# A change to a kernel

A Trainium2 kernel in Tile. Each change is traced through the code before it is run; then its result is given, and at the end why.

## The inputs

From the reference program:

~~~python
D_MODEL = 1024
BATCH = 1
SEQ = 2048
DEPTH = 1
HEAD_DIM = 64
N_Q_HEADS = 8
N_KV_HEADS = 2
GQ = N_Q_HEADS // N_KV_HEADS
WINDOW = 128
BLOCK = 128
ROPE_THETA = 10000.0
D_A = N_Q_HEADS * HEAD_DIM
D_KV = N_KV_HEADS * HEAD_DIM
CHUNK = 128
N_GROUPS = 4
D_B = D_MODEL // 2
GROUP_W = D_B // N_GROUPS
EPS = 1e-6
NEG = -1e30
SPLIT_SIZES = [D_A, D_KV, D_KV, D_A,
               D_B, D_B, D_B,
               2 * D_MODEL]
SPLIT_IDX = [int(s) for s in np.cumsum(SPLIT_SIZES)[:-1]]
D_IN = int(sum(SPLIT_SIZES))
kernel_name = "hybrid_swa_sink_gmlp_gated_block"
_drawn_inputs = setup_inputs
def setup_inputs(seed: int = 0) -> dict:
    key = jax.random.key(seed)
    ks = jax.random.split(key, 18)
    f32 = jnp.float32
    nrm = lambda k, shape, s: jax.random.normal(k, shape, f32) * s
    x = jax.random.normal(ks[0], (BATCH, SEQ, D_MODEL), f32)
    c = jax.random.normal(ks[1], (BATCH, D_MODEL), f32)
    positions = jnp.broadcast_to(jnp.arange(SEQ, dtype=jnp.int32), (BATCH, SEQ))
    return {
        "x": x,
        "c": c,
        "positions": positions,
        "w_ada": nrm(ks[2], (DEPTH, D_MODEL, 3 * D_MODEL), 0.5 * D_MODEL ** -0.5),
        "b_ada": nrm(ks[3], (DEPTH, 3 * D_MODEL), 0.02),
        "g_pre": 1.0 + nrm(ks[4], (DEPTH, D_MODEL), 0.05),
        "g_post": 1.0 + nrm(ks[5], (DEPTH, D_MODEL), 0.05),
        "w_in": nrm(ks[6], (DEPTH, D_MODEL, D_IN), D_MODEL ** -0.5),
        "sinks": nrm(ks[7], (DEPTH, N_Q_HEADS), 1.0),
        "ln_v_g": 1.0 + nrm(ks[8], (DEPTH, D_B), 0.05),
        "ln_v_b": nrm(ks[9], (DEPTH, D_B), 0.02),
        "w_s": nrm(ks[10], (DEPTH, N_GROUPS, CHUNK, CHUNK), CHUNK ** -0.5),
        "b_s": 1.0 + nrm(ks[11], (DEPTH, N_GROUPS, CHUNK), 0.1),
        "w_proj_a": nrm(ks[12], (DEPTH, D_A, D_MODEL), D_A ** -0.5),
        "w_proj_b": nrm(ks[13], (DEPTH, D_B, D_MODEL), D_B ** -0.5),
        "w_out": nrm(ks[14], (DEPTH, D_MODEL, D_MODEL), D_MODEL ** -0.5),
    }
def setup_inputs(seed=0):
    import zlib
    import numpy as np
    out = dict(_drawn_inputs(seed))
    spreads = {}
    factors = {'g_post': 3.502, 'sinks': 37.504, 'ln_v_g': 8.0, 'ln_v_b': 35.317, 'b_s': 2.746}
    for name, (base, spread) in spreads.items():
        noise = np.random.default_rng([zlib.crc32(name.encode()), seed]).standard_normal(out[name].shape)
        drawn = base * np.exp(spread * noise) if base else spread * noise
        out[name] = __import__('jax').numpy.asarray(drawn.astype(out[name].dtype))
    for name, factor in factors.items():
        out[name] = (out[name] * factor).astype(out[name].dtype)
    return out
~~~

## The kernel

This version passes the check below.

~~~python
import math
from contextlib import ExitStack
import concourse.bass as bass
import concourse.tile as tile
from concourse import mybir
from concourse._compat import with_exitstack
F32 = mybir.dt.float32
F32R = mybir.dt.float32r
I32 = mybir.dt.int32
AF = mybir.ActivationFunctionType
ALU = mybir.AluOpType
AX = mybir.AxisListType
P = 128
D = 1024
KT = D // P
SEQ = 2048
TG = 512
NG = SEQ // TG
TT = TG // P
NEG = -1e30
EPS = 1e-6
SM = 0.125
MAGIC = 12582912.0
C_C, C_BSH, C_BSC, C_GPRE, C_LNG, C_LNB, C_INV, C_SGN = 0, 8, 16, 24, 32, 36, 40, 41
NCOL = 42
def _pieces(v, bits):
    hi = round(v * 2.0**bits) / 2.0**bits
    return hi, v - hi
TWO_PI = 2.0 * math.pi
D1 = math.remainder(2.0**22, TWO_PI)
D0 = math.remainder(2.0**12, TWO_PI)
D1A, D1B = _pieces(D1, 11)
D0A, D0B = _pieces(D0, 11)
P1, P2 = _pieces(TWO_PI, 11)
@with_exitstack
def hybrid_block(ctx: ExitStack, tc: tile.TileContext, xt, x, wss, wgate, wB, wA, wF, wP, wO,
                 colc, rowc, bs, sinks, ws, pos, consts, mcp, out):
    nc = tc.nc
    act, dve, pool, pe = nc.scalar, nc.vector, nc.gpsimd, nc.tensor
    cp = ctx.enter_context(tc.tile_pool(name="cp", bufs=1))
    wp = ctx.enter_context(tc.tile_pool(name="wp", bufs=3))
    hp = ctx.enter_context(tc.tile_pool(name="hp", bufs=16))
    sp = ctx.enter_context(tc.tile_pool(name="sp", bufs=8))
    tp = ctx.enter_context(tc.tile_pool(name="tp", bufs=4))
    xp = ctx.enter_context(tc.tile_pool(name="xp", bufs=2))
    mp = ctx.enter_context(tc.tile_pool(name="mp", bufs=4))
    ps = ctx.enter_context(tc.tile_pool(name="ps", bufs=6, space=bass.MemoryType.PSUM))
    pS = ctx.enter_context(tc.tile_pool(name="pS", bufs=1, space=bass.MemoryType.PSUM))
    uid = [0]
    def nm(s):
        uid[0] += 1
        return f"{s}_{uid[0]}"
    def const(shape, name, dt=F32):
        return cp.tile(shape, dt, tag=name, name=name)
    def big(tag, dt=F32):
        pl = hp if tag == "h" else (tp if tag in ("u", "z", "t") else sp)
        return pl.tile([P, TG], dt, tag=tag, name=nm(tag))
    def small(n, tag):
        return mp.tile([P, n], F32, tag=tag, name=nm(tag))
    def bank():
        return ps.tile([P, 512], F32, tag="g", name=nm("g"))
    col = const([P, NCOL], "col")
    nc.sync.dma_start(col, colc)
    x_t = {}
    def load_x(g, tt):
        t = xp.tile([P, D], F32, tag="x", name=nm("x"))
        nc.sync.dma_start(t, x[g * TT + tt])
        return t
    cst = const([P, 3 * P], "cst")
    nc.scalar.dma_start(cst, consts)
    ident, mC, mP = cst[:, 0:P], cst[:, P : 2 * P], cst[:, 2 * P : 3 * P]
    mcpt = const([P, P], "mcpt", I32)
    nc.scalar.dma_start(mcpt, mcp)
    snk = const([P, 16], "snk")
    nc.scalar.dma_start(snk, sinks.broadcast_to([P, 16]))
    ones = const([P, P], "ones")
    dve.memset(ones, 1.0)
    nhalf = const([P, 4], "nhalf")
    dve.memset(nhalf, -0.5)
    neg = const([P, 1], "neg")
    pool.memset(neg, NEG)
    snk8 = const([P, 16], "snk8")
    dve.tensor_scalar(out=snk8, in0=snk, scalar1=1.0 / SM, scalar2=None, op0=ALU.mult)
    def pow_rstd(dst, src, scale):
        n = src.shape[1]
        v = small(n, "pw")
        pool.tensor_scalar(out=v, in0=src, scalar1=scale, scalar2=EPS, op0=ALU.mult, op1=ALU.add)
        pool.tensor_tensor(out=dst, in0=v, in1=nhalf[:, :n], op=ALU.pow)
    blocks = []
    for g in range(NG):
        blocks += [(wB[kt], 768) for kt in range(KT)]
        for hf in range(2):
            blocks += [(wA[hf][:, a * 320 : b * 320], (b - a) * 320) for a, b in ((0, 3), (3, 6), (6, 8))]
        n = 0
        for _ in range(11):
            blocks.append((wF[n], D))
            n += 1
        for j in range(KT):
            blocks += [(wF[n], D), (wF[n + 1], D), (wP[j], D)]
            n += 2
        blocks += [(wO[hf, kp], D) for hf in range(2) for kp in range(4)]
    raws, convs = {}, {}
    st = {"fetch": 0, "conv": 0, "get": 0}
    def w_fetch():
        i = st["fetch"]
        if i >= len(blocks):
            return
        src, n = blocks[i]
        r = wp.tile([P, D], F32, tag="wr", name=nm("wr"))
        nc.sync.dma_start(r[:, :n], src)
        raws[i] = r
        st["fetch"] += 1
    def w_conv():
        i = st["conv"]
        if i >= len(blocks):
            return
        n = blocks[i][1]
        r = raws.pop(i)
        hi = wp.tile([P, D], F32R, tag="wh", name=nm("wh"))
        lo = wp.tile([P, D], F32R, tag="wl", name=nm("wl"))
        act.copy(hi[:, :n], r[:, :n])
        dve.tensor_tensor(out=lo[:, :n], in0=r[:, :n], in1=hi[:, :n].bitcast(F32), op=ALU.subtract)
        convs[i] = (hi, lo)
        st["conv"] += 1
    def w_get():
        i = st["get"]
        while st["fetch"] < min(len(blocks), i + 5):
            if st["fetch"] >= st["conv"] + 3:
                w_conv()
            w_fetch()
        while st["conv"] < min(len(blocks), i + 3):
            w_conv()
        st["get"] += 1
        return convs.pop(i)
    def mm3(o, a, b, first, last):
        pe.matmul(o, a[0], b[0], start=first, stop=False)
        pe.matmul(o, a[0], b[1], start=False, stop=False)
        pe.matmul(o, a[1], b[0], start=False, stop=last)
    def split(src, dst_h, dst_l):
        act.copy(dst_h, src)
        dve.tensor_tensor(out=dst_l, in0=src, in1=dst_h.bitcast(F32), op=ALU.subtract)
    A = const([P, KT], "A")
    SH = const([P, KT], "SH")
    def h_stats(g):
        ss = small(TT, "ss")
        for tt in range(TT):
            xt_ = load_x(g, tt)
            act.activation(out=xt_, in_=xt_, func=AF.Square, accum_out=ss[:, tt : tt + 1])
        rs = small(TT, "rs")
        pow_rstd(rs, ss, 1.0 / D)
        rb = bank()
        for tt in range(TT):
            pe.matmul(rb[:, tt * P : (tt + 1) * P], rs[:, tt : tt + 1].broadcast_to([P, P]), ident,
                      start=True, stop=True)
        rbs = big("t")
        act.copy(rbs, rb)
        return rbs
    def h_load(g, kt):
        t = big("z")
        nc.sync.dma_start(t, xt[g, kt])
        return t
    def h_tile(kt, xk, rbs):
        dve.scalar_tensor_tensor(out=xk, in0=xk, scalar=A[:, kt : kt + 1], in1=rbs, op0=ALU.mult, op1=ALU.mult)
        hi = big("h", F32R)
        lo = big("h", F32R)
        act.activation(out=hi, in_=xk, func=AF.Identity, bias=SH[:, kt : kt + 1], scale=1.0)
        dve.scalar_tensor_tensor(out=lo, in0=xk, scalar=SH[:, kt : kt + 1], in1=hi.bitcast(F32),
                                 op0=ALU.add, op1=ALU.subtract)
        return hi, lo
    th = small(KT, "cth")
    cact = const([P, KT], "cact")
    act.activation(out=th, in_=col[:, C_C : C_C + KT], func=AF.Tanh, scale=0.5)
    dve.scalar_tensor_tensor(out=cact, in0=th, scalar=1.0, in1=col[:, C_C : C_C + KT], op0=ALU.add, op1=ALU.mult)
    dve.tensor_scalar(out=cact, in0=cact, scalar1=0.5, scalar2=None, op0=ALU.mult)
    rbs0 = h_stats(0)
    h_cur = []
    adatags = ("ya", "yb", "mA", "mB")
    for kt in range(KT):
        xk = h_load(0, kt)
        acc = tp.tile([P, 2 * P], F32, tag="acc", name=nm("acc"), bufs=2)
        for q in range(4):
            w = big(adatags[(kt * 4 + q) % 4])
            nc.sync.dma_start(w, wss[kt][:, q * 512 : (q + 1) * 512])
            for e in range(2):
                kk = 2 * q + e
                src = w[:, e * 256 : (e + 1) * 256]
                sc = cact[:, kk : kk + 1]
                if kk == 0:
                    dve.tensor_scalar(out=acc, in0=src, scalar1=sc, scalar2=None, op0=ALU.mult)
                else:
                    dve.scalar_tensor_tensor(out=acc, in0=src, scalar=sc, in1=acc, op0=ALU.mult, op1=ALU.add)
        pa = pS.tile([P, 2, 512], F32, tag="s", name=nm("s"))
        pe.matmul(pa[:, 0, 0:2], acc[:, 0:P], ones[:, 0:2], start=True, stop=True)
        pe.matmul(pa[:, 0, 2:4], acc[:, P : 2 * P], ones[:, 0:2], start=True, stop=True)
        dve.tensor_scalar(out=SH[:, kt : kt + 1], in0=pa[:, 0, 0:1], scalar1=col[:, C_BSH + kt : C_BSH + kt + 1],
                          scalar2=None, op0=ALU.add)
        dve.tensor_scalar(out=A[:, kt : kt + 1], in0=pa[:, 0, 2:3], scalar1=col[:, C_BSC + kt : C_BSC + kt + 1],
                          scalar2=1.0, op0=ALU.add, op1=ALU.add)
        dve.tensor_tensor(out=A[:, kt : kt + 1], in0=A[:, kt : kt + 1], in1=col[:, C_GPRE + kt : C_GPRE + kt + 1],
                          op=ALU.mult)
        h_cur.append(h_tile(kt, xk, rbs0))
        if kt < 2:
            w_fetch()
    kst = [[const([P, 5 * P], f"k{kv}{s}", F32R) for s in range(2)] for kv in range(2)]
    V = const([P, 5, P], "V")
    dve.memset(V[:, 0, :], 0.0)
    zz = tp.tile([P, P], F32, tag="acc", name=nm("acc"), bufs=2)
    pool.memset(zz, 0.0)
    for kv in range(2):
        for s in range(2):
            act.copy(kst[kv][s][:, 0:P], zz)
    vn = const([P, TT, 512], "vn")
    wT = const([P, 4, P], "wT")
    Tt = const([P, 4, P], "Tt")
    gg = const([P, D], "gg")
    cosT = const([P, TG], "cosT")
    sinT = const([P, TG], "sinT")
    Ct = const([P, TG], "Ct")
    St = const([P, TG], "St")
    def setup_rope():
        pi_ = sp.tile([P, TG], I32, tag="ya", name=nm("ya"))
        for g in range(NG):
            nc.gpsimd.dma_start(pi_[32 * g : 32 * (g + 1), :], pos[g : g + 1, :].broadcast_to([32, TG]))
        a, n1, r, n0, s = big("ya"), big("ya"), big("ya"), big("ya"), big("ya")
        def tsc(o, i, s1, op0, s2=None, op1=None):
            if op1 is None:
                dve.tensor_scalar(out=o, in0=i, scalar1=s1, scalar2=None, op0=op0)
            else:
                dve.tensor_scalar(out=o, in0=i, scalar1=s1, scalar2=s2, op0=op0, op1=op1)
        def stt(o, i, sc, i1):
            dve.scalar_tensor_tensor(out=o, in0=i, scalar=sc, in1=i1, op0=ALU.mult, op1=ALU.add)
        dve.tensor_copy(a, pi_)
        tsc(a, a, col[:, C_INV : C_INV + 1], ALU.mult)
        tsc(n1, a, 2.0**-22, ALU.mult, MAGIC, ALU.add)
        tsc(n1, n1, -MAGIC, ALU.add)
        stt(r, n1, -(2.0**22), a)
        tsc(n0, r, 2.0**-12, ALU.mult, MAGIC, ALU.add)
        tsc(n0, n0, -MAGIC, ALU.add)
        stt(r, n0, -(2.0**12), r)
        tsc(a, r, MAGIC * 2.0**-11, ALU.add)
        tsc(a, a, -MAGIC * 2.0**-11, ALU.add)
        dve.tensor_tensor(out=r, in0=r, in1=a, op=ALU.subtract)
        stt(s, n1, D1A, a)
        stt(s, n0, D0A, s)
        stt(r, n1, D1B, r)
        stt(r, n0, D0B, r)
        dve.tensor_tensor(out=a, in0=s, in1=r, op=ALU.add)
        tsc(a, a, 1.0 / TWO_PI, ALU.mult, MAGIC, ALU.add)
        tsc(a, a, -MAGIC, ALU.add)
        stt(s, a, -P1, s)
        stt(r, a, -P2, r)
        dve.tensor_tensor(out=r, in0=s, in1=r, op=ALU.add)
        tsc(r, r, 3.1415925, ALU.min, -3.1415925, ALU.max)
        act.activation(out=sinT, in_=r, func=AF.Sin)
        tsc(a, r, -1.0, ALU.mult)
        dve.tensor_tensor(out=a, in0=a, in1=r, op=ALU.max)
        tsc(a, a, -1.0, ALU.mult, math.pi / 2, ALU.add)
        act.activation(out=cosT, in_=a, func=AF.Sin)
    def load_rope(g):
        for r in range(4):
            nc.gpsimd.dma_start(Ct[32 * r : 32 * (r + 1), :], cosT[32 * g : 32 * (g + 1), :])
            nc.gpsimd.dma_start(St[32 * r : 32 * (r + 1), :], sinT[32 * g : 32 * (g + 1), :])
    def setup_sgu():
        nc.gpsimd.dma_start(wT, ws)
        pool.affine_select(out=wT, in_=wT, pattern=[[0, 4], [1, P]], compare_op=ALU.is_ge, fill=0.0,
                           base=0, channel_multiplier=-1)
        rw = bank()
        pe.matmul(rw, ones, wT.rearrange("p g t -> p (g t)"), start=True, stop=True)
        nc.gpsimd.dma_start(Tt.rearrange("p g t -> p (g t)"), bs.broadcast_to([P, 512]))
        for g in range(4):
            dve.scalar_tensor_tensor(out=Tt[:, g, :], in0=rw[:, g * P : (g + 1) * P],
                                     scalar=col[:, C_LNB + g : C_LNB + g + 1], in1=Tt[:, g, :],
                                     op0=ALU.mult, op1=ALU.add)
    def setup_gate():
        for i in range(16):
            kk, hf = i // 2, i % 2
            w = big("mB")
            nc.sync.dma_start(w, wgate[kk][:, hf * 512 : (hf + 1) * 512])
            o = gg[:, hf * 512 : (hf + 1) * 512]
            if kk == 0:
                dve.tensor_scalar(out=o, in0=w, scalar1=cact[:, 0:1], scalar2=None, op0=ALU.mult)
            else:
                dve.scalar_tensor_tensor(out=o, in0=w, scalar=cact[:, kk : kk + 1], in1=o, op0=ALU.mult, op1=ALU.add)
        bg = xp.tile([P, D], F32, tag="x", name=nm("x"))
        gp = xp.tile([P, D], F32, tag="x", name=nm("x"))
        nc.gpsimd.dma_start(bg, rowc[0:1, :].broadcast_to([P, D]))
        nc.gpsimd.dma_start(gp, rowc[1:2, :].broadcast_to([P, D]))
        for hf in range(2):
            o = gg[:, hf * 512 : (hf + 1) * 512]
            b = bank()
            pe.matmul(b, ones, o, start=True, stop=True)
            dve.tensor_tensor(out=o, in0=b, in1=bg[:, hf * 512 : (hf + 1) * 512], op=ALU.add)
            dve.tensor_tensor(out=o, in0=o, in1=gp[:, hf * 512 : (hf + 1) * 512], op=ALU.mult)
    def feat_unit(h, mid=None):
        hi, lo = w_get()
        b = bank()
        for kt in range(KT):
            sl = slice(kt * P, (kt + 1) * P)
            mm3(b, (hi[:, sl], lo[:, sl]), h[kt], kt == 0, kt == KT - 1)
            if mid is not None and kt == KT // 2 - 1:
                mid()
        return b
    def silu2(b, dst):
        t = big("t")
        act.activation(out=t, in_=b, func=AF.Tanh, scale=0.5)
        dve.scalar_tensor_tensor(out=dst, in0=t, scalar=1.0, in1=b, op0=ALU.add, op1=ALU.mult)
    def rope(raw, rot):
        dve.tensor_tensor(out=raw, in0=raw, in1=Ct, op=ALU.mult)
        dve.scalar_tensor_tensor(out=rot, in0=rot, scalar=col[:, C_SGN : C_SGN + 1], in1=St, op0=ALU.mult, op1=ALU.mult)
        dve.tensor_tensor(out=raw, in0=raw, in1=rot, op=ALU.add)
    def rotate(raw):
        rot = big("yb")
        for r in range(4):
            s = r ^ 1
            nc.gpsimd.dma_start(rot[32 * r : 32 * (r + 1), :], raw[32 * s : 32 * (s + 1), :])
        return rot
    def group(g, h):
        load_rope(g)
        if g > 0:
            for kv in range(2):
                for s in range(2):
                    act.copy(kst[kv][s][:, 0:P], kst[kv][s][:, 4 * P : 5 * P].bitcast(F32))
            act.copy(V[:, 0, :], V[:, 4, :])
        accs = [bank() for _ in range(6)]
        for kt in range(KT):
            hi, lo = w_get()
            for i in range(6):
                sl = slice(i * P, (i + 1) * P)
                mm3(accs[i], (hi[:, sl], lo[:, sl]), h[kt], kt == 0, kt == KT - 1)
        raws_ = []
        for i in range(5):
            r = big("ya")
            if i % 2 == 0:
                act.copy(r, accs[i])
            else:
                dve.tensor_copy(r, accs[i])
            raws_.append((r, rotate(r)))
        u = [big("u")]
        act.activation(out=u[0], in_=accs[5], func=AF.Gelu)
        va = []
        for hf in range(2):
            acc = [bank() for _ in range(TT)]
            va.append(acc)
            kt = 0
            for n in (3, 3, 2):
                hi, lo = w_get()
                for i in range(n):
                    sl = slice(i * 320, (i + 1) * 320)
                    for tt in range(TT):
                        ts_ = slice(tt * P, (tt + 1) * P)
                        mm3(acc[tt][:, 0:320], (h[kt][0][:, ts_], h[kt][1][:, ts_]), (hi[:, sl], lo[:, sl]),
                            kt == 0, kt == KT - 1)
                    kt += 1
                if hf == 0 and kt == 3:
                    qst = []
                    for i, (r, rot) in enumerate(raws_):
                        rope(r, rot)
                        if i == 0:
                            ks = slice(P, 5 * P)
                            for kv in range(2):
                                src = r[64 * kv : 64 * (kv + 1), :]
                                own = slice(64 * kv, 64 * (kv + 1))
                                oth = slice(64 * (1 - kv), 64 * (2 - kv))
                                act.copy(kst[kv][0][own, ks], src)
                                act.copy(kst[kv][0][oth, ks], src)
                                hs = kst[kv][0][own, ks].bitcast(F32)
                                dve.tensor_tensor(out=kst[kv][1][own, ks], in0=src, in1=hs, op=ALU.subtract)
                                dve.tensor_tensor(out=kst[kv][1][oth, ks], in0=src, in1=hs, op=ALU.subtract)
                        else:
                            pair = []
                            for kv in range(2):
                                q = big("mA", F32R)
                                src = r[64 * kv : 64 * (kv + 1), :]
                                own = slice(64 * kv, 64 * (kv + 1))
                                oth = slice(64 * (1 - kv), 64 * (2 - kv))
                                act.copy(q[own, :], src)
                                dve.tensor_tensor(out=q[oth, :], in0=src, in1=q[own, :].bitcast(F32), op=ALU.subtract)
                                pair.append(q)
                            qst.append(pair)
            for tt in range(TT):
                if hf == 0:
                    act.activation(out=vn[:, tt, 0:320], in_=acc[tt][:, 0:320], func=AF.Gelu)
                else:
                    act.activation(out=vn[:, tt, 320:512], in_=acc[tt][:, 0:192], func=AF.Gelu)
                    dve.tensor_copy(V[:, tt + 1, :], acc[tt][:, 192:320])
        mv = small(2 * TT, "mv")
        for tt in range(TT):
            bst = small(6, "bst")
            dve.bn_stats(out=bst, in_=vn[:, tt, :])
            dve.bn_aggr(out=mv[:, 2 * tt : 2 * tt + 2], in_=bst)
        rv = small(TT, "rv")
        pow_rstd(rv, mv.rearrange("p (t two) -> p t two", two=2)[:, :, 1], 1.0)
        for tt in range(TT):
            dve.tensor_scalar(out=vn[:, tt, :], in0=vn[:, tt, :], scalar1=mv[:, 2 * tt : 2 * tt + 1],
                              scalar2=rv[:, tt : tt + 1], op0=ALU.subtract, op1=ALU.mult)
        for i in range(3):
            b = feat_unit(h)
            t = big("u")
            act.activation(out=t, in_=b, func=AF.Gelu)
            u.append(t)
        units = [(q, pr) for q in range(4) for pr in range(2)]
        ya = [(big("ya", F32R), big("ya", F32R)) for _ in range(4)]
        za = []
        state = {}
        def att_scores(n):
            q, pr = units[n]
            S = pS.tile([P, 2, 512], F32, tag="s", name=nm("s"))
            for b2 in range(2):
                blk = 2 * pr + b2
                for kv in range(2):
                    o = S[:, b2, kv * 256 : (kv + 1) * 256]
                    lq = qst[q][kv][:, blk * P : (blk + 1) * P]
                    pe.matmul(o, lq, kst[kv][0][:, blk * P : (blk + 2) * P], start=True, stop=False)
                    pe.matmul(o, lq, kst[kv][1][:, blk * P : (blk + 2) * P], start=False, stop=True)
            S4 = S.rearrange("p b (k j) -> p (b k) j", k=2)
            if g == 0 and pr == 0:
                dve.copy_predicated(S4[:, 0:2, P : 2 * P], mcpt[:, None, :].broadcast_to([P, 2, P]),
                                    neg.unsqueeze(2).broadcast_to([P, 2, P]))
                dve.copy_predicated(S4[:, 2:4, P : 2 * P], mcpt[:, None, :].broadcast_to([P, 2, P]), S4[:, 2:4, 0:P])
            else:
                dve.copy_predicated(S4[:, :, P : 2 * P], mcpt[:, None, :].broadcast_to([P, 4, P]), S4[:, :, 0:P])
            mx = small(4, "mx")
            dve.tensor_reduce(out=mx, in_=S4[:, :, P : 2 * P], axis=AX.X, op=ALU.max)
            dve.tensor_tensor(out=mx, in0=mx, in1=snk8[:, q * 4 : (q + 1) * 4], op=ALU.max)
            nb = small(4, "nb")
            dve.tensor_scalar(out=nb, in0=mx, scalar1=-SM, scalar2=None, op0=ALU.mult)
            es = small(4, "es")
            dve.tensor_tensor(out=es, in0=snk[:, q * 4 : (q + 1) * 4], in1=nb, op=ALU.add)
            Pt = big("mB")
            sm = small(4, "sm")
            for m in range(4):
                act.activation(out=Pt[:, m * P : (m + 1) * P], in_=S4[:, m, P : 2 * P], func=AF.Exp, scale=SM,
                               bias=nb[:, m : m + 1], accum_out=sm[:, m : m + 1])
            act.activation(out=es, in_=es, func=AF.Exp)
            dve.tensor_tensor(out=sm, in0=sm, in1=es, op=ALU.add)
            rc = small(4, "rc")
            dve.reciprocal(out=rc, in_=sm)
            P4 = Pt.rearrange("p (m j) -> p m j", m=4)
            dve.tensor_tensor(out=P4, in0=P4, in1=rc.unsqueeze(2).broadcast_to([P, 4, P]), op=ALU.mult)
            state[n] = Pt
        def att_trans(n):
            Pt = state[n]
            b = bank()
            for m in range(4):
                pe.transpose(b[:, m * P : (m + 1) * P], Pt[:, m * P : (m + 1) * P], ident)
            b4 = b.rearrange("p (m j) -> p m j", m=4)
            pc, pp = big("mB"), big("mB")
            dve.tensor_tensor(out=pc.rearrange("p (m j) -> p m j", m=4), in0=b4,
                              in1=mC[:, None, :].broadcast_to([P, 4, P]), op=ALU.mult)
            dve.tensor_tensor(out=pp.rearrange("p (m j) -> p m j", m=4), in0=b4,
                              in1=mP[:, None, :].broadcast_to([P, 4, P]), op=ALU.mult)
            state[n] = (pc, pp)
        def att_pv(n):
            q, pr = units[n]
            pc, pp = state.pop(n)
            b = bank()
            for b2 in range(2):
                blk = 2 * pr + b2
                for k, src in ((1, pc), (0, pp)):
                    for kv in range(2):
                        m = b2 * 2 + kv
                        pe.matmul(b[64 * kv : 64 * (kv + 1), b2 * P : (b2 + 1) * P],
                                  V[:, blk + k, 64 * kv : 64 * (kv + 1)], src[:, m * P : (m + 1) * P],
                                  start=(k == 1), stop=(k == 0))
            sl = slice(pr * 256, (pr + 1) * 256)
            t = big("t")
            dve.tensor_tensor(out=t[:, 0:256], in0=b[:, 0:256], in1=za[q][:, sl], op=ALU.mult)
            act.activation(out=ya[q][0][:, sl], in_=t[:, 0:256], func=AF.Copy, scale=0.5)
            dve.scalar_tensor_tensor(out=ya[q][1][:, sl], in0=t[:, 0:256], scalar=0.5,
                                     in1=ya[q][0][:, sl].bitcast(F32), op0=ALU.mult, op1=ALU.subtract)
        yb = []
        def sv_unit(c):
            b = bank()
            for ch in range(TT):
                pe.matmul(b[:, ch * P : (ch + 1) * P], vn[:, ch, c * P : (c + 1) * P], wT[:, c, :],
                          start=True, stop=True)
            t = big("t")
            dve.scalar_tensor_tensor(out=t.rearrange("p (c t) -> p c t", c=TT),
                                     in0=b.rearrange("p (c t) -> p c t", c=TT),
                                     scalar=col[:, C_LNG + c : C_LNG + c + 1],
                                     in1=Tt[:, c, None, :].broadcast_to([P, TT, P]), op0=ALU.mult, op1=ALU.add)
            dve.tensor_tensor(out=t, in0=t, in1=u[c], op=ALU.mult)
            hi, lo = big("yb", F32R), big("yb", F32R)
            act.activation(out=hi, in_=t, func=AF.Copy, scale=0.5)
            dve.scalar_tensor_tensor(out=lo, in0=t, scalar=0.5, in1=hi.bitcast(F32), op0=ALU.mult, op1=ALU.subtract)
            yb.append((hi, lo))
        plan = ["a", "a", "b", "a", "b", "a", "b", "b"]
        att_scores(0)
        nb_ = 0
        for n in range(8):
            mid = (lambda k=n - 1: att_pv(k)) if n > 0 else None
            b = feat_unit(h, mid)
            if plan[n] == "a":
                t = big("z")
                silu2(b, t)
                za.append(t)
            else:
                t = big("t")
                silu2(b, t)
                dve.tensor_tensor(out=u[nb_], in0=u[nb_], in1=t, op=ALU.mult)
                nb_ += 1
            att_trans(n)
            if n + 1 < 8:
                att_scores(n + 1)
            if plan[n] == "b":
                sv_unit(nb_ - 1)
        merged = []
        for j in range(KT):
            mid = (lambda: att_pv(7)) if j == 0 else None
            ba = feat_unit(h, mid)
            ta = big("t")
            act.activation(out=ta, in_=ba, func=AF.Tanh, scale=0.5)
            bb = feat_unit(h)
            tb = big("t")
            act.activation(out=tb, in_=bb, func=AF.Tanh, scale=0.5)
            hi, lo = w_get()
            prs = []
            for s, y in ((0, ya), (1, yb)):
                b = bank()
                for kt in range(4):
                    sl = slice((s * 4 + kt) * P, (s * 4 + kt + 1) * P)
                    mm3(b, (hi[:, sl], lo[:, sl]), y[kt], kt == 0, kt == 3)
                prs.append(b)
            dve.scalar_tensor_tensor(out=ta, in0=ta, scalar=1.0, in1=prs[0], op0=ALU.add, op1=ALU.mult)
            dve.scalar_tensor_tensor(out=tb, in0=tb, scalar=1.0, in1=prs[1], op0=ALU.add, op1=ALU.mult)
            dve.tensor_tensor(out=ta, in0=ta, in1=tb, op=ALU.add)
            mh, ml = big("mA", F32R), big("mB", F32R)
            act.activation(out=mh, in_=ta, func=AF.Copy, scale=0.5)
            dve.scalar_tensor_tensor(out=ml, in0=ta, scalar=0.5, in1=mh.bitcast(F32), op0=ALU.mult, op1=ALU.subtract)
            merged.append((mh, ml))
        h_next, rbs = [], None
        y0s, ss = [], small(2 * TT, "yss")
        for hf in range(2):
            acc = [bank() for _ in range(TT)] if hf == 0 else [bank(), bank()]
            if hf == 1:
                s = pS.tile([P, 2, 512], F32, tag="s", name=nm("s"))
                acc += [s[:, 0, :], s[:, 1, :]]
            for kp in range(4):
                hi, lo = w_get()
                for e in range(2):
                    kt = 2 * kp + e
                    sl = slice(e * 512, (e + 1) * 512)
                    for tt in range(TT):
                        ts_ = slice(tt * P, (tt + 1) * P)
                        mm3(acc[tt], (merged[kt][0][:, ts_], merged[kt][1][:, ts_]), (hi[:, sl], lo[:, sl]),
                            kt == 0, kt == KT - 1)
                if g + 1 < NG and hf == 0 and kp == 0:
                    rbs = h_stats(g + 1)
                if g + 1 < NG and (hf, kp) >= (0, 2) and len(h_next) < KT:
                    for _ in range(2):
                        kt = len(h_next)
                        h_next.append(h_tile(kt, h_load(g + 1, kt), rbs))
            for tt in range(TT):
                if hf == 0:
                    y0 = big("u")
                    act.copy(y0, acc[tt])
                    y0s.append(y0)
                    junk = big("t")
                    act.activation(out=junk, in_=y0, func=AF.Square, accum_out=ss[:, tt : tt + 1])
                else:
                    junk = big("t")
                    act.activation(out=junk, in_=acc[tt], func=AF.Square,
                                   accum_out=ss[:, TT + tt : TT + tt + 1])
        st_ = small(TT, "yst")
        dve.tensor_tensor(out=st_, in0=ss[:, 0:TT], in1=ss[:, TT : 2 * TT], op=ALU.add)
        ry = small(TT, "ry")
        pow_rstd(ry, st_, 1.0 / D)
        for tt in range(TT):
            xr = load_x(g, tt)
            for hf in range(2):
                src = y0s[tt] if hf == 0 else acc[tt]
                t = big("t")
                sl = slice(hf * 512, (hf + 1) * 512)
                dve.scalar_tensor_tensor(out=t, in0=src, scalar=ry[:, tt : tt + 1], in1=gg[:, sl],
                                         op0=ALU.mult, op1=ALU.mult)
                dve.tensor_tensor(out=xr[:, sl], in0=xr[:, sl], in1=t, op=ALU.add)
            nc.scalar.dma_start(out[(g * TT + tt) * P : (g * TT + tt + 1) * P, :], xr)
        return h_next
    setup_rope()
    setup_sgu()
    setup_gate()
    for g in range(NG):
        h_cur = group(g, h_cur)
def _layout(inputs):
    import numpy as np
    a = {k: np.asarray(v) for k, v in inputs.items()}
    f = np.ascontiguousarray
    x = a["x"][0]
    r = {}
    r["xt"] = f(x.reshape(NG, TG, KT, P).transpose(0, 2, 3, 1))
    r["x"] = f(x.reshape(SEQ // P, P, D))
    wada = a["w_ada"][0].reshape(KT, P, 3, KT, P)
    r["wss"] = f(wada[:, :, :2].transpose(3, 1, 0, 2, 4)).reshape(KT, P, 2048)
    r["wgate"] = f(wada[:, :, 2]).reshape(KT, P, D)
    w = a["w_in"][0]
    o = np.cumsum([0, 512, 128, 128, 512, 512, 512, 512, 2048])
    wq, wk, wv, wza, wu, wvb, wzb, wg = (w[:, o[i] : o[i + 1]] for i in range(8))
    heads = np.arange(512).reshape(2, 4, 64).transpose(1, 0, 2).reshape(-1)
    wq, wza = wq[:, heads], wza[:, heads]
    def tiles(m):
        return m.reshape(KT, P, -1, P).transpose(2, 1, 0, 3).reshape(-1, P, KT * P)
    r["wB"] = f(np.concatenate([wk, wq, wu[:, :P]], axis=1).reshape(KT, P, 768))
    wa = np.concatenate([wvb, wv], axis=1).reshape(KT, P, 2, 320)
    r["wA"] = f(wa.transpose(2, 1, 0, 3)).reshape(2, P, KT * 320)
    tu, tza, tzb, tg = tiles(wu), tiles(wza), tiles(wzb), tiles(wg)
    seq = [tu[1], tu[2], tu[3], tza[0], tza[1], tzb[0], tza[2], tzb[1], tza[3], tzb[2], tzb[3]]
    for j in range(KT):
        seq += [tg[j], tg[KT + j]]
    r["wF"] = f(np.stack(seq))
    pa = a["w_proj_a"][0][heads].reshape(4, P, KT, P)
    pb = a["w_proj_b"][0].reshape(4, P, KT, P)
    r["wP"] = f(np.concatenate([pa, pb]).transpose(2, 1, 0, 3)).reshape(KT, P, D)
    r["wO"] = f(a["w_out"][0].reshape(4, 2, P, 2, 512).transpose(3, 0, 2, 1, 4)).reshape(2, 4, P, D)
    col = np.zeros((P, NCOL), np.float32)
    ba = a["b_ada"][0].reshape(3, KT, P)
    col[:, C_C : C_C + 8] = a["c"][0].reshape(KT, P).T
    col[:, C_BSH : C_BSH + 8] = ba[0].T
    col[:, C_BSC : C_BSC + 8] = ba[1].T
    col[:, C_GPRE : C_GPRE + 8] = a["g_pre"][0].reshape(KT, P).T
    col[:, C_LNG : C_LNG + 4] = a["ln_v_g"][0].reshape(4, P).T
    col[:, C_LNB : C_LNB + 4] = a["ln_v_b"][0].reshape(4, P).T
    inv = np.float32(10000.0) ** (-np.arange(32, dtype=np.float32) / np.float32(32))
    col[:, C_INV] = np.tile(inv, 4)
    col[:, C_SGN] = np.tile(np.repeat(np.float32([-1.0, 1.0]), 32), 2)
    r["colc"] = col
    r["rowc"] = f(np.stack([a["b_ada"][0][2048:], a["g_post"][0]]))
    r["bs"] = f(a["b_s"][0].reshape(1, 512))
    sk = a["sinks"][0].reshape(2, 4).T
    r["sinks"] = f(np.stack([sk, sk], axis=1).reshape(1, 16))
    r["ws"] = f(a["w_s"][0].transpose(2, 0, 1))
    r["pos"] = f(a["positions"].reshape(NG, TG))
    i = np.arange(P)
    le = (i[:, None] <= i[None, :]).astype(np.float32)
    r["consts"] = f(np.concatenate([np.eye(P, dtype=np.float32), le, 1.0 - le], axis=1))
    r["mcp"] = (i[None, :] > i[:, None]).astype(np.int32)
    return r
_ORDER = ["xt", "x", "wss", "wgate", "wB", "wA", "wF", "wP", "wO", "colc", "rowc", "bs", "sinks", "ws", "pos",
          "consts", "mcp"]
def kernel(**inputs):
    import numpy as _np
    import concourse.bacc as _bacc
    import concourse.tile as _tile
    from concourse import mybir as _mybir
    from concourse.bass_utils import run_bass_kernel_spmd as _run
    data = _layout(inputs)
    nc = _bacc.Bacc("TRN2", target_bir_lowering=False, num_devices=1)
    arrays, args = {}, []
    for name in _ORDER:
        a = data[name]
        arrays[f"in_{name}"] = a
        args.append(nc.dram_tensor(f"in_{name}", a.shape, _mybir.dt.from_np(a.dtype), kind="ExternalInput").ap())
    args.append(nc.dram_tensor("out_0", (SEQ, D), _mybir.dt.float32, kind="ExternalOutput").ap())
    with _tile.TileContext(nc) as tc:
        hybrid_block(tc, *args)
    r = _run(nc, [arrays], core_ids=[0])
    return r.results[0]["out_0"].reshape(1, SEQ, D)
~~~

## The check

Each version is built for the chip and then run in the instruction-level simulator with its race detector on. The run must end, and the outputs must be finite and agree with the reference within bounds. A version can fail by a data race, a semaphore race, a deadlock, NaN or inf, wrong values, a read of memory that it has not written, or a refusal by the build. The simulator fills memory that was never written with NaN and refuses most reads of bytes that still belong to an earlier tile. Tile gives a tile its slot at its first write; tiles of one tag take their slots in the order in which the code first writes them, while other ready work may be reordered; a deadlock over slots is found when the kernel is built.

## Change 1, to the kernel above

~~~diff
--- before.py
+++ after.py
@@ -86,19 +86,24 @@
         v = small(n, "pw")
         pool.tensor_scalar(out=v, in0=src, scalar1=scale, scalar2=EPS, op0=ALU.mult, op1=ALU.add)
         pool.tensor_tensor(out=dst, in0=v, in1=nhalf[:, :n], op=ALU.pow)
-    blocks = []
+    NB = 7
+    blocks, kept = [], []
     for g in range(NG):
-        blocks += [(wB[kt], 768) for kt in range(KT)]
+        if g == 0:
+            blocks += [(wB[kt], NB * P) for kt in range(KT)]
+        else:
+            blocks += [(wF[n], D) for n in range(NB)]
         for hf in range(2):
             blocks += [(wA[hf][:, a * 320 : b * 320], (b - a) * 320) for a, b in ((0, 3), (3, 6), (6, 8))]
-        n = 0
-        for _ in range(11):
+        n = NB
+        for _ in range(10):
             blocks.append((wF[n], D))
             n += 1
         for j in range(KT):
             blocks += [(wF[n], D), (wF[n + 1], D), (wP[j], D)]
             n += 2
-        blocks += [(wO[hf, kp], D) for hf in range(2) for kp in range(4)]
+        blocks += [(wO[hf, kp], D) for hf, kp in ((0, 0), (0, 1), (1, 0), (0, 2), (1, 1), (0, 3), (1, 2), (1, 3))]
+        kept += [len(blocks) - 6, len(blocks) - 4, len(blocks) - 2, len(blocks) - 1]
     raws, convs = {}, {}
     st = {"fetch": 0, "conv": 0, "get": 0}
     def w_fetch():
@@ -116,20 +121,29 @@
             return
         n = blocks[i][1]
         r = raws.pop(i)
+        st["conv"] += 1
+        if i in kept:
+            pairs = []
+            for e in range(2):
+                hi, lo = big("ya", F32R), big("yb", F32R)
+                split(r[:, e * 512 : (e + 1) * 512], hi, lo)
+                pairs.append((hi, lo))
+            convs[i] = pairs
+            return
         hi = wp.tile([P, D], F32R, tag="wh", name=nm("wh"))
         lo = wp.tile([P, D], F32R, tag="wl", name=nm("wl"))
         act.copy(hi[:, :n], r[:, :n])
         dve.tensor_tensor(out=lo[:, :n], in0=r[:, :n], in1=hi[:, :n].bitcast(F32), op=ALU.subtract)
         convs[i] = (hi, lo)
-        st["conv"] += 1
+    def w_ahead():
+        while st["fetch"] < min(len(blocks), st["conv"] + 3):
+            w_fetch()
     def w_get():
         i = st["get"]
-        while st["fetch"] < min(len(blocks), i + 5):
-            if st["fetch"] >= st["conv"] + 3:
-                w_conv()
-            w_fetch()
+        w_ahead()
         while st["conv"] < min(len(blocks), i + 3):
             w_conv()
+            w_ahead()
         st["get"] += 1
         return convs.pop(i)
     def mm3(o, a, b, first, last):
@@ -146,15 +160,16 @@
         for tt in range(TT):
             xt_ = load_x(g, tt)
             act.activation(out=xt_, in_=xt_, func=AF.Square, accum_out=ss[:, tt : tt + 1])
+        rbs = big("t")
+        bcast_rstd(ss, bank(), rbs)
+        return rbs
+    def bcast_rstd(ss, rb, rbs):
         rs = small(TT, "rs")
         pow_rstd(rs, ss, 1.0 / D)
-        rb = bank()
         for tt in range(TT):
             pe.matmul(rb[:, tt * P : (tt + 1) * P], rs[:, tt : tt + 1].broadcast_to([P, P]), ident,
                       start=True, stop=True)
-        rbs = big("t")
         act.copy(rbs, rb)
-        return rbs
     def h_load(g, kt):
         t = big("z")
         nc.sync.dma_start(t, xt[g, kt])
@@ -172,12 +187,29 @@
     act.activation(out=th, in_=col[:, C_C : C_C + KT], func=AF.Tanh, scale=0.5)
     dve.scalar_tensor_tensor(out=cact, in0=th, scalar=1.0, in1=col[:, C_C : C_C + KT], op0=ALU.add, op1=ALU.mult)
     dve.tensor_scalar(out=cact, in0=cact, scalar1=0.5, scalar2=None, op0=ALU.mult)
-    rbs0 = h_stats(0)
-    h_cur = []
+    xk0 = []
+    for kt in range(KT):
+        xk = tp.tile([P, TG], F32, tag="zu"[kt % 2], name=nm("x0"))
+        nc.sync.dma_start(xk, xt[0, kt])
+        xk0.append(xk)
+    sq = xp.tile([P, D], F32, tag="x", name="sq")[:, 0:TG]
+    for kt in range(KT):
+        if kt == 0:
+            act.activation(out=sq, in_=xk0[kt], func=AF.Square)
+        else:
+            t = big("t")
+            act.activation(out=t, in_=xk0[kt], func=AF.Square)
+            dve.tensor_tensor(out=sq, in0=sq, in1=t, op=ALU.add)
+    s0 = pS.tile([P, 2, 512], F32, tag="s", name="s0")
+    for tt in range(TT):
+        pe.matmul(s0[:, 1, 2 * tt : 2 * tt + 2], sq[:, tt * P : (tt + 1) * P], ones[:, 0:2], start=True, stop=True)
+    ss0 = small(TT, "ss")
+    dve.tensor_copy(ss0, s0[:, 1, 0 : 2 * TT].rearrange("p (t two) -> p t two", two=2)[:, :, 0])
+    rbs0 = big("t")
+    bcast_rstd(ss0, s0[:, 0, :], rbs0)
     adatags = ("ya", "yb", "mA", "mB")
-    for kt in range(KT):
-        xk = h_load(0, kt)
-        acc = tp.tile([P, 2 * P], F32, tag="acc", name=nm("acc"), bufs=2)
+    def ada(kt):
+        accs = [tp.tile([P, 2 * P], F32, tag=f"acc{i}", name=nm("acc"), bufs=1) for i in range(2)]
         for q in range(4):
             w = big(adatags[(kt * 4 + q) % 4])
             nc.sync.dma_start(w, wss[kt][:, q * 512 : (q + 1) * 512])
@@ -185,26 +217,28 @@
                 kk = 2 * q + e
                 src = w[:, e * 256 : (e + 1) * 256]
                 sc = cact[:, kk : kk + 1]
-                if kk == 0:
+                acc = accs[e]
+                if kk < 2:
                     dve.tensor_scalar(out=acc, in0=src, scalar1=sc, scalar2=None, op0=ALU.mult)
                 else:
                     dve.scalar_tensor_tensor(out=acc, in0=src, scalar=sc, in1=acc, op0=ALU.mult, op1=ALU.add)
-        pa = pS.tile([P, 2, 512], F32, tag="s", name=nm("s"))
-        pe.matmul(pa[:, 0, 0:2], acc[:, 0:P], ones[:, 0:2], start=True, stop=True)
-        pe.matmul(pa[:, 0, 2:4], acc[:, P : 2 * P], ones[:, 0:2], start=True, stop=True)
-        dve.tensor_scalar(out=SH[:, kt : kt + 1], in0=pa[:, 0, 0:1], scalar1=col[:, C_BSH + kt : C_BSH + kt + 1],
+        return accs
+    def ada_fin(kt, accs):
+        o = s0[:, 1, 16 + 4 * kt : 20 + 4 * kt]
+        for i in range(2):
+            for e in range(2):
+                pe.matmul(o[:, 2 * i : 2 * i + 2], accs[e][:, i * P : (i + 1) * P], ones[:, 0:2],
+                          start=e == 0, stop=e == 1)
+        dve.tensor_scalar(out=SH[:, kt : kt + 1], in0=o[:, 0:1], scalar1=col[:, C_BSH + kt : C_BSH + kt + 1],
                           scalar2=None, op0=ALU.add)
-        dve.tensor_scalar(out=A[:, kt : kt + 1], in0=pa[:, 0, 2:3], scalar1=col[:, C_BSC + kt : C_BSC + kt + 1],
+        dve.tensor_scalar(out=A[:, kt : kt + 1], in0=o[:, 2:3], scalar1=col[:, C_BSC + kt : C_BSC + kt + 1],
                           scalar2=1.0, op0=ALU.add, op1=ALU.add)
         dve.tensor_tensor(out=A[:, kt : kt + 1], in0=A[:, kt : kt + 1], in1=col[:, C_GPRE + kt : C_GPRE + kt + 1],
                           op=ALU.mult)
-        h_cur.append(h_tile(kt, xk, rbs0))
-        if kt < 2:
-            w_fetch()
     kst = [[const([P, 5 * P], f"k{kv}{s}", F32R) for s in range(2)] for kv in range(2)]
     V = const([P, 5, P], "V")
     dve.memset(V[:, 0, :], 0.0)
-    zz = tp.tile([P, P], F32, tag="acc", name=nm("acc"), bufs=2)
+    zz = big("t")[:, 0:P]
     pool.memset(zz, 0.0)
     for kv in range(2):
         for s in range(2):
@@ -218,10 +252,10 @@
     Ct = const([P, TG], "Ct")
     St = const([P, TG], "St")
     def setup_rope():
-        pi_ = sp.tile([P, TG], I32, tag="ya", name=nm("ya"))
+        pi_ = sp.tile([P, TG], I32, tag="mA", name=nm("mA"))
         for g in range(NG):
             nc.gpsimd.dma_start(pi_[32 * g : 32 * (g + 1), :], pos[g : g + 1, :].broadcast_to([32, TG]))
-        a, n1, r, n0, s = big("ya"), big("ya"), big("ya"), big("ya"), big("ya")
+        a, n1, r, n0, s = big("mA"), big("mA"), big("mA"), big("mA"), big("mA")
         def tsc(o, i, s1, op0, s2=None, op1=None):
             if op1 is None:
                 dve.tensor_scalar(out=o, in0=i, scalar1=s1, scalar2=None, op0=op0)
@@ -315,28 +349,49 @@
             nc.gpsimd.dma_start(rot[32 * r : 32 * (r + 1), :], raw[32 * s : 32 * (s + 1), :])
         return rot
     def group(g, h):
-        load_rope(g)
         if g > 0:
+            load_rope(g)
             for kv in range(2):
                 for s in range(2):
                     act.copy(kst[kv][s][:, 0:P], kst[kv][s][:, 4 * P : 5 * P].bitcast(F32))
             act.copy(V[:, 0, :], V[:, 4, :])
-        accs = [bank() for _ in range(6)]
-        for kt in range(KT):
-            hi, lo = w_get()
-            for i in range(6):
-                sl = slice(i * P, (i + 1) * P)
-                mm3(accs[i], (hi[:, sl], lo[:, sl]), h[kt], kt == 0, kt == KT - 1)
-        raws_ = []
-        for i in range(5):
-            r = big("ya")
-            if i % 2 == 0:
-                act.copy(r, accs[i])
+        raws_, u = [], []
+        def evict(i, b):
+            if i < 5:
+                r = big("ya")
+                if i % 2 == 0:
+                    act.copy(r, b)
+                else:
+                    dve.tensor_copy(r, b)
+                raws_.append((r, rotate(r)))
             else:
-                dve.tensor_copy(r, accs[i])
-            raws_.append((r, rotate(r)))
-        u = [big("u")]
-        act.activation(out=u[0], in_=accs[5], func=AF.Gelu)
+                t = big("u")
+                act.activation(out=t, in_=b, func=AF.Gelu)
+                u.append(t)
+        if g == 0:
+            accs = [bank() for _ in range(6)] + [s0[:, 0, :]]
+            nxt = ada(0)
+            ada_fin(0, nxt)
+            h.append(h_tile(0, xk0[0], rbs0))
+            for kt in range(KT):
+                hi, lo = w_get()
+                if kt + 1 < KT:
+                    nxt = ada(kt + 1)
+                for i in range(NB):
+                    sl = slice(i * P, (i + 1) * P)
+                    mm3(accs[i], (hi[:, sl], lo[:, sl]), h[kt], kt == 0, kt == KT - 1)
+                    if i == 2 and kt + 1 < KT:
+                        ada_fin(kt + 1, nxt)
+                        h.append(h_tile(kt + 1, xk0[kt + 1], rbs0))
+            for i in range(NB):
+                evict(i, accs[i])
+            setup_rope()
+            load_rope(0)
+            setup_sgu()
+            setup_gate()
+        else:
+            for i in range(NB):
+                evict(i, feat_unit(h))
         va = []
         for hf in range(2):
             acc = [bank() for _ in range(TT)]
@@ -393,7 +448,7 @@
         for tt in range(TT):
             dve.tensor_scalar(out=vn[:, tt, :], in0=vn[:, tt, :], scalar1=mv[:, 2 * tt : 2 * tt + 1],
                               scalar2=rv[:, tt : tt + 1], op0=ALU.subtract, op1=ALU.mult)
-        for i in range(3):
+        for i in range(2):
             b = feat_unit(h)
             t = big("u")
             act.activation(out=t, in_=b, func=AF.Gelu)
@@ -530,55 +585,52 @@
             merged.append((mh, ml))
         h_next, rbs = [], None
         y0s, ss = [], small(2 * TT, "yss")
-        for hf in range(2):
-            acc = [bank() for _ in range(TT)] if hf == 0 else [bank(), bank()]
-            if hf == 1:
-                s = pS.tile([P, 2, 512], F32, tag="s", name=nm("s"))
-                acc += [s[:, 0, :], s[:, 1, :]]
-            for kp in range(4):
-                hi, lo = w_get()
-                for e in range(2):
-                    kt = 2 * kp + e
-                    sl = slice(e * 512, (e + 1) * 512)
-                    for tt in range(TT):
-                        ts_ = slice(tt * P, (tt + 1) * P)
-                        mm3(acc[tt], (merged[kt][0][:, ts_], merged[kt][1][:, ts_]), (hi[:, sl], lo[:, sl]),
-                            kt == 0, kt == KT - 1)
-                if g + 1 < NG and hf == 0 and kp == 0:
-                    rbs = h_stats(g + 1)
-                if g + 1 < NG and (hf, kp) >= (0, 2) and len(h_next) < KT:
-                    for _ in range(2):
-                        kt = len(h_next)
-                        h_next.append(h_tile(kt, h_load(g + 1, kt), rbs))
-            for tt in range(TT):
-                if hf == 0:
-                    y0 = big("u")
-                    act.copy(y0, acc[tt])
-                    y0s.append(y0)
-                    junk = big("t")
-                    act.activation(out=junk, in_=y0, func=AF.Square, accum_out=ss[:, tt : tt + 1])
-                else:
-                    junk = big("t")
-                    act.activation(out=junk, in_=acc[tt], func=AF.Square,
-                                   accum_out=ss[:, TT + tt : TT + tt + 1])
-        st_ = small(TT, "yst")
-        dve.tensor_tensor(out=st_, in0=ss[:, 0:TT], in1=ss[:, TT : 2 * TT], op=ALU.add)
-        ry = small(TT, "ry")
-        pow_rstd(ry, st_, 1.0 / D)
+        acc = [bank() for _ in range(TT)]
+        wo = []
+        for kp in range(4):
+            hi, lo = w_get()
+            for e in range(2):
+                kt = 2 * kp + e
+                sl = slice(e * 512, (e + 1) * 512)
+                for tt in range(TT):
+                    ts_ = slice(tt * P, (tt + 1) * P)
+                    mm3(acc[tt], (merged[kt][0][:, ts_], merged[kt][1][:, ts_]), (hi[:, sl], lo[:, sl]),
+                        kt == 0, kt == KT - 1)
+            if kp == 0 and g + 1 < NG:
+                rbs = h_stats(g + 1)
+            if kp > 0:
+                wo += w_get()
+        wo += w_get()
+        for tt in range(TT):
+            y0 = big("u")
+            act.copy(y0, acc[tt])
+            y0s.append(y0)
+            junk = big("t")
+            act.activation(out=junk, in_=y0, func=AF.Square, accum_out=ss[:, tt : tt + 1])
         for tt in range(TT):
             xr = load_x(g, tt)
+            b = bank()
+            ts_ = slice(tt * P, (tt + 1) * P)
+            for kt in range(KT):
+                mm3(b, (merged[kt][0][:, ts_], merged[kt][1][:, ts_]), wo[kt], kt == 0, kt == KT - 1)
+            if g + 1 < NG:
+                for _ in range(2):
+                    kt = len(h_next)
+                    h_next.append(h_tile(kt, h_load(g + 1, kt), rbs))
+            junk = big("t")
+            act.activation(out=junk, in_=b, func=AF.Square, accum_out=ss[:, TT + tt : TT + tt + 1])
+            ry = small(1, "ry")
+            dve.tensor_tensor(out=ry, in0=ss[:, tt : tt + 1], in1=ss[:, TT + tt : TT + tt + 1], op=ALU.add)
+            pow_rstd(ry, ry, 1.0 / D)
             for hf in range(2):
-                src = y0s[tt] if hf == 0 else acc[tt]
+                src = y0s[tt] if hf == 0 else b
                 t = big("t")
                 sl = slice(hf * 512, (hf + 1) * 512)
-                dve.scalar_tensor_tensor(out=t, in0=src, scalar=ry[:, tt : tt + 1], in1=gg[:, sl],
-                                         op0=ALU.mult, op1=ALU.mult)
+                dve.scalar_tensor_tensor(out=t, in0=src, scalar=ry, in1=gg[:, sl], op0=ALU.mult, op1=ALU.mult)
                 dve.tensor_tensor(out=xr[:, sl], in0=xr[:, sl], in1=t, op=ALU.add)
-            nc.scalar.dma_start(out[(g * TT + tt) * P : (g * TT + tt + 1) * P, :], xr)
+            nc.sync.dma_start(out[(g * TT + tt) * P : (g * TT + tt + 1) * P, :], xr)
         return h_next
-    setup_rope()
-    setup_sgu()
-    setup_gate()
+    h_cur = []
     for g in range(NG):
         h_cur = group(g, h_cur)
 def _layout(inputs):
@@ -599,11 +651,12 @@
     wq, wza = wq[:, heads], wza[:, heads]
     def tiles(m):
         return m.reshape(KT, P, -1, P).transpose(2, 1, 0, 3).reshape(-1, P, KT * P)
-    r["wB"] = f(np.concatenate([wk, wq, wu[:, :P]], axis=1).reshape(KT, P, 768))
+    r["wB"] = f(np.concatenate([wk, wq, wu[:, : 2 * P]], axis=1).reshape(KT, P, 896))
     wa = np.concatenate([wvb, wv], axis=1).reshape(KT, P, 2, 320)
     r["wA"] = f(wa.transpose(2, 1, 0, 3)).reshape(2, P, KT * 320)
     tu, tza, tzb, tg = tiles(wu), tiles(wza), tiles(wzb), tiles(wg)
-    seq = [tu[1], tu[2], tu[3], tza[0], tza[1], tzb[0], tza[2], tzb[1], tza[3], tzb[2], tzb[3]]
+    tk, tq = tiles(wk), tiles(wq)
+    seq = [tk[0], tq[0], tq[1], tq[2], tq[3], tu[0], tu[1], tu[2], tu[3], tza[0], tza[1], tzb[0], tza[2], tzb[1], tza[3], tzb[2], tzb[3]]
     for j in range(KT):
         seq += [tg[j], tg[KT + j]]
     r["wF"] = f(np.stack(seq))
~~~

### Trace

**Step 1, the hunks in order.**
- `blocks`/`kept`: g 0 takes eight wB blocks of 896 columns and later groups take `wF[0..6]`. The wO blocks are interleaved, and four indices per group go into `kept`.
- `w_conv`, `w_ahead`, `w_get`: kept blocks split into `ya`/`yb` tiles, and the fetch rule changes (tags wr, wh, wl).
- `bcast_rstd` is factored out of `h_stats`.
- Start: `xk0` on tags z/u, `sq` on tag x, `s0` on pS. `ada`/`ada_fin` use acc0/acc1 with one slot each. `zz` moves to tag t.
- `setup_rope` moves from ya to mA.
- `group`: seven projections. For g 0 the ada work and the setup calls are inside.
- The u loop runs 2 trips instead of 3.
- The output phase is rewritten, and the out DMA moves to `nc.sync`.
- `_layout`: wB has 896 columns and `seq` has six more entries.

**Step 2, weight order.** `seq` is k, q0–q3, u0–u3 (indices 0–8), then eight za/zb entries (9–16), then gates from 17. The list starts at `n = NB` = 7 and runs 10 trips: 7, 8 (u2, u3), then 9–16. Gates start at n = 17. The consumer calls `feat_unit` twice for u, eight times in `plan`, then the gates, so the counts agree. In g 0, wB columns are k (128), q (512) and u (256), 896 in all, and 896 ≤ D fits `wr`. `wq` is head-permuted before `tiles(wq)`. `evict` sends 0–4 to `raws_` and 5, 6 to `u`, then u2 and u3 follow, so `u[c]` is right.

**Step 3, kept indices.** The eight wO positions are 0:(0,0) 1:(0,1) 2:(1,0) 3:(0,2) 4:(1,1) 5:(0,3) 6:(1,2) 7:(1,3). The offsets −6, −4, −2, −1 are positions 2, 4, 6, 7, all with hf 1. The consumer takes 0 at kp 0, 1 and 2 at kp 1, 3 and 4 at kp 2, 5 and 6 at kp 3, then 7. `wo += w_get()` extends by two pairs each time, so `wo[2*kp+e]` is the right K tile. For a kept block `convs[i] = pairs` is a list, while ordinary blocks stay tuples.

**Step 4, weight slots.** At the first `w_get`, `w_ahead` fetches 0, 1, 2 (three wr). `w_conv` reads 0, conv becomes 1, and fetch 3 takes the slot of 0, whose readers are already in the code. So `raws.pop(i)` always finds its entry. `w_get(i)` converts up to i+2, so wh holds i, i+1, i+2, and the last use of i−1 is written earlier. In the output phase, `w_get(pos1)` converts pos3 with pos1 live; pos5 is converted at `w_get(pos3)`; the next group's first block is converted at `w_get(pos6)`. Never more than three are live. At the end the `min(len(blocks), …)` bounds hold.

**Step 5, do the kept tiles wedge ya/yb?** The first kept conversion comes at `w_get(pos0)`, since pos0+3 covers pos2. `y[kt]` is last read in the j = 7 projection, already written by then. Four kept blocks times two pairs give 8 ya and 8 yb, exactly eight slots each. The next writers of these tags are `evict`/`rotate` in the next group, after the tt = 3 `mm3`. Those matmuls need only `merged`, `wo` and a bank. No cycle forms.

**Step 6, the other tags.**
- z/u: four each for `xk0`, freed by `h_tile`; the first other u is in `evict`, after all eight. `y0s` takes four u after the sv units, and they free one by one before the next `evict(5)`.
- t: seven squares, then `rbs0`, `zz`. `rbs0` lives through `h_tile(7)` and only `zz` stands beside it. In the output phase `rbs` holds one of four, and junk and t turn over in the other three.
- h: 16 tiles for eight pairs. New ones are written after the last `feat_unit`.
- x: `sq`, `bg`, `gp`, four stats tiles, then `xr`; two slots, each freed by a finished use.
- mA: `pi_` plus five makes 6 ≤ 8. mB: the gate tiles turn over, and `ml` needs 8 after Pt, pc and pp are finished.
- acc0/acc1: `ada(kt+1)` is written after `ada_fin(kt)`, so one slot is enough.

SBUF: acc is 2 × 1 KiB as before, so there is no material growth.

**Step 7, PSUM banks.** Tag g has 6 banks and `s0` has 2, 8 in all. In g 0, six `bank()` plus `s0[:,0,:]` fill seven, and `ada_fin` writes only `s0[:,1,:]`, columns 16+4kt: 16–19 at kt 0, 28–31 at kt 3, 44–47 at kt 7. The sums of squares take columns 0–7. Does a start in bank 1 hurt `accs[6]`? The Trainium skill's PSUM page says `first_mm` clears only its own 2 KiB bank, so bank 0 keeps its bits. `rb` in bank 0 is copied out before `accs[6]` starts there, a dependency within one tile. No `bank()` is asked for while the six are held. `setup_sgu` asks after the evictions.

**Step 8, the group inside ada_fin.** Order: i0e0 (start), i0e1, i1e0 (start), i1e1. If i1e0 ran ahead of i0e1, which is tempting since `accs[0]` may be ready sooner, its start would clear the bank's bits and i0e1 would overwrite. SH would then be wrong. The four write the same bank of one tile, and two TensorE accesses to one bank are kept in queue order; the PSUM page adds that matmuls start and complete in program order. As issued, each group ends before the next begins. This remains the thinnest closure. The maths holds: `accs[e]` takes kk = e, 2+e, 4+e, 6+e, with `kk < 2` initialising each, and their sum is the old acc.

**Step 9, start statistics.** `sq[p,t]` sums eight squares. A matmul against ones gives the sum over p for token tt·128+m in column 2tt. `[:, :, 0]` picks columns 0, 2, 4, 6, giving [P,4]. VectorE reads PSUM with a single PSUM input, and Pool touches only SBUF in `pow_rstd`. `rbs0[m,n]` = rstd of token n, as before.

**Step 10, order in group 0.** `h` starts empty. `h[0]` is appended before the loop and `h[kt+1]` at i == 2, before trip kt+1. At kt = 7 both guards skip. `SH`/`A` column kt is written just before `h_tile(kt)`. `setup_rope`, then `load_rope(0)`, precede `rope` at `kt == 3` of hf 0. `setup_sgu` precedes `sv_unit`, and `gg` precedes the output. `split` and `big` exist before the first `w_conv` call, which is in `group`.

**Step 11, output phase.** `b` is [P,512] and the moving operands are [P,512] F32R tiles written by `split`. `ry` is [P,1], `nhalf[:, :1]` matches, and `ss` columns tt and 4+tt are both written first. Two `h_tile` per tt gives 8. `rbs` is made at kp 0. PSUM g: four acc, one stats bank and a sixth, with acc freed by the `y0` copies. The out DMA on sync waits for `xr`; the later sync loads in code order are not needed by it, so the queue cannot close a cycle. The next reuse of that `xr` slot is tracked.

**Step 12, weighing.** No fault was found. The riskiest new access is the interleaved start in `s0[:, 1, …]`, closed by the order `for i … for e` with `start=e == 0, stop=e == 1` in one bank. Next is the exact fit of eight ya/yb, closed by all y reads coming before `w_get(pos0)`. The forecast is a pass, with the residual risk in the scheduling of those matmuls or in slot handling.

Verdict before the run: it passes the check (chance of passing: 82 in 100).

### Result

The version passed the check.

## Why change 1 passed

A near version deadlocked:

~~~text
DeadlockException: Deadlock detected!
Tile x_599_3095 (needed by I-3096, InstDMACopy from kernel.py::67) is waiting for a slot of tag 'x' of pool 'xp' (bufs=2); all of that tag's slots are held by x_573_2985, x_586_3040.
Tile ya_141_708 (needed by I-715, InstTensorScalarPtr from kernel.py::263) is waiting for a slot of tag 'ya' of pool 'sp' (bufs=8); all of that tag's slots are held by ya_125_661, ya_127_668, ya_129_675, ya_131_682, ya_133_689, ya_138_705, ya_139_706, ya_140_707.
Tile wh_264_1391 (needed by I-1393, InstTensorCopy from kernel.py::135) is waiting for a slot of tag 'wh' of pool 'wp' (bufs=3); all of that tag's slots are held by wh_210_1163, wh_230_1233, wh_246_1305.
[cut]
~~~

From that version to this one:

~~~diff
--- before.py
+++ after.py
@@ -253,8 +253,8 @@
     St = const([P, TG], "St")
     def setup_rope():
-        pi_ = sp.tile([P, TG], I32, tag="ya", name=nm("ya"))
+        pi_ = sp.tile([P, TG], I32, tag="mA", name=nm("mA"))
         for g in range(NG):
             nc.gpsimd.dma_start(pi_[32 * g : 32 * (g + 1), :], pos[g : g + 1, :].broadcast_to([32, TG]))
-        a, n1, r, n0, s = big("ya"), big("ya"), big("ya"), big("ya"), big("ya")
+        a, n1, r, n0, s = big("mA"), big("mA"), big("mA"), big("mA"), big("mA")
         def tsc(o, i, s1, op0, s2=None, op1=None):
             if op1 is None:
~~~

The easiest place to break was slot supply in group 0. `setup_rope()` now runs after `evict(i, accs[i])`, when the five `r = big("ya")` tiles kept in `raws_` are still waiting for `rope(r, rot)` inside the first va pass. In the near version `pi_` and its five scratch tiles also took `ya`. `pi_` can go after `dve.tensor_copy(a, pi_)`, but `a`, `n1`, `r`, `n0` and `s` then make 5 + 5 = 10 tiles for 8 slots.

The message shows this stop. The holders ya_125, 127, 129, 131 and 133 are likely the five raw tiles (`rotate` takes the even numbers), and ya_138, 139 and 140 are `a`, `n1` and `r`. ya_141, `n0`, waits. The raw tiles are freed only by rope work that needs `cosT`/`sinT`, which `setup_rope` has not yet produced. The x and wh waits are likely queued behind it.

Here `tag="mA"` and `big("mA")` keep the scratch apart. The ada tiles on mA have been consumed, and the eight `q = big("mA", F32R)` tiles are first written after `setup_rope`, so at most 6 of 8 slots are in use. The starting kernel used `ya` safely because `setup_rope()` ran before any group. The deciding rule, slots given at first write in code order per tag, comes from the check's text; the message confirms it.

On a chip. No chip run of this version is shown, and a pass in the simulator leaves that open.

The trace in hindsight. The forecast was right. Step 6 covers the deciding place with "`pi_` plus five makes 6 ≤ 8". That count is true, but the step never says that five `ya` tiles are live across `setup_rope()`, so the reason for the move from ya to mA was missed. Step 5 counts `ya` only for the kept weights. Step 8 rests on the rule that Tile keeps the four `ada_fin` matmuls, which write the same bank of one tile, in code order; the pass supports the values in the simulator only. The pass also settles the exact fit of eight kept pairs in ya and yb, the three wh/wl slots and the x slots.

To carry over. When setup code moves to after tiles of the same tag are produced but before they are consumed, add the long-lived tiles to the setup's own peak and compare with `bufs`, especially if their consumer needs the setup's result.
